# A change to a kernel

A Trainium2 kernel in raw Bass. Each change is traced through the code before it is run; then its result is given, and at the end why.

## The inputs

From the reference program:

~~~python
D_MODEL = 2048
BATCH = 1
SEQ = 512
DEPTH = 2
N_MIXERS = 2
BLOCK = 128
NEG_INF = -1e30
RMS_EPS = 1e-6
FOX_HEAD_DIM = 64
FOX_HEADS = D_MODEL // FOX_HEAD_DIM
FOX_WIDTH = FOX_HEADS * FOX_HEAD_DIM
FOX_IN = 4 * FOX_WIDTH + FOX_HEADS
SWA_HEAD_DIM = 64
SWA_Q_HEADS = D_MODEL // SWA_HEAD_DIM
SWA_KV_HEADS = SWA_Q_HEADS // 8
SWA_GROUP = SWA_Q_HEADS // SWA_KV_HEADS
SWA_WINDOW = 128
SWA_WIDTH = SWA_Q_HEADS * SWA_HEAD_DIM
SWA_KV_WIDTH = SWA_KV_HEADS * SWA_HEAD_DIM
SWA_IN = 2 * SWA_WIDTH + 2 * SWA_KV_WIDTH
ROPE_THETA = 500000.0
ROT_DIM = SWA_HEAD_DIM // 4
N_FOX_LAYERS = (DEPTH + 1) // 2
N_SWA_LAYERS = DEPTH // 2
DEPTH_2 = 1
CHUNK = 64
D_RWKV = D_MODEL // 2
D_HGRN = D_MODEL - D_RWKV
RWKV_HEAD = 64
RWKV_HEADS = D_RWKV // RWKV_HEAD
DECAY_RANK = max(32, int(round(1.8 * D_RWKV ** 0.5 / 32)) * 32)
A_RANK = max(32, int(round(1.8 * D_RWKV ** 0.5 / 32)) * 32)
VRES_RANK = max(32, int(round(1.3 * D_RWKV ** 0.5 / 32)) * 32)
HGRN_EXPAND = 128
def setup_inputs(seed=0):
    out = dict(first_inputs(seed))
    for name, value in second_inputs(seed + 1).items():
        if name != "x":
            out[name + "_2"] = value
    return out
def setup_inputs(seed=0):
    import zlib
    import numpy as np
    out = dict(_drawn_inputs(seed))
    spreads = {}
    factors = {'norm_g': 6.604,
     'swa_sinks': 34.329,
     'final_g': 2.683,
     'w_decay_up_2': 8.0,
     'a0_2': 7.577,
     'a_up_2': 2.82,
     'k_k_2': 45.332,
     'k_a_2': 6.186,
     'ln_x_w_2': 20.57,
     'ln_x_b_2': 47.664,
     'g_norm_w_2': 15.595,
     'ln_b_2': 2.809}
    for name, (base, spread) in spreads.items():
        noise = np.random.default_rng([zlib.crc32(name.encode()), seed]).standard_normal(out[name].shape)
        drawn = base * np.exp(spread * noise) if base else spread * noise
        out[name] = __import__('jax').numpy.asarray(drawn.astype(out[name].dtype))
    for name, factor in factors.items():
        out[name] = (out[name] * factor).astype(out[name].dtype)
    return out
~~~

## The kernel

This version passes the check below. Parts that the changes do not touch are left out, as marked.

~~~python
from contextlib import ExitStack
import numpy as np
import concourse.bass as bass
from concourse import mybir
F32 = mybir.dt.float32
F32R = mybir.dt.float32r
BF16 = mybir.dt.bfloat16
U8 = mybir.dt.uint8
ALU = mybir.AluOpType
ACT = mybir.ActivationFunctionType
AX_X = mybir.AxisListType.X
P = 128
D = 2048
SEQ = 512
TT = SEQ // P
KT = D // P
N = 512
HD = 64
GROUPS = D // N
GH = N // HD
HEADS = D // HD
PAIRS = HEADS // 2
# ... lines 23 to 33 left out
NEG = -1e30
# ... lines 35 to 55 left out
UNITS0 = 8 * PAIRS
# ... lines 57 to 61 left out
def build(nc, a, out):
    with ExitStack() as ctx:
# ... lines 64 to 74 left out
        banks = [ctx.enter_context(nc.psum_tensor(f"bank{b}", [P, N], F32)) for b in range(8)]
        ident = sb("ident", [P, P])
        identb = sb("identb", [P, P], BF16)
        maskb = sb("maskb", [P, 2 * P], BF16)
# ... lines 79 to 84 left out
        class Carve:
            def __init__(self, region, at_=0):
                self.region, self.at = region, at_
            def __call__(self, *shape, dt=F32):
                n = int(np.prod(shape))
                words = n if dt == F32 else (n * 2 + 3) // 4
                v = self.region[:, self.at:self.at + words]
                self.at += words
                assert self.at <= self.region.shape[1], self.at
# ... lines 94 to 101 left out
        dve_step, act_step = sem("dve_step"), sem("act_step")
        class Steps:
            def __init__(self, eng, s):
                self.eng, self.s, self.n = eng, s, 0
            def __call__(self, ins):
                self.n += 1
                ins.then_inc(self.s, 1)
                self.eng.wait_ge(self.s, self.n)
        eps = {e: small[:, 12 + k:13 + k] for k, e in enumerate((RMS_EPS, LN_EPS, GN_EPS, HGRN_EPS))}
        def programs():
# ... lines 112 to 122 left out
            p_at = fx.at
            prob = fx(2, SEQ)
            pt_at = fx.at
            probt = fx(TT, SEQ)
            assert fx.at <= 8704
            fx.at = 8704
            xb = [fx(TT, N) for _ in range(2)]
            probts = [probt, xb[1]]
            scratch = Carve(area, p_at)
            w_f = scratch(KT, HEADS)
            scratch.at = pt_at
            acc, sq = scratch(SEQ), scratch(2, SEQ)
# ... lines 135 to 141 stand in the diff
            rope_at = sx.at - 4 * SEQ
            kdup = sgs[:, 0, :].rearrange("p (t n) -> p t n", t=TT)
            diag = sgs[:, 1, :].rearrange("p (t n) -> p t n", t=TT)
            sx.at = 8704
            qt, sgate = sx(4, SEQ), sx(4, SEQ)
            ropes = [area[:, rope_at + 256 * i:rope_at + 256 * (i + 1)] for i in range(4)]
            cos_, sin_ = sx(TT, ROT), sx(TT, ROT)
            sinkb, nsinkb = small[:, 144:176], small[:, 176:208]
            nmax, rsum, rden, nmax2, esink, den = [stat[:, 8 * i:8 + 8 * i] for i in range(6)]
# ... lines 151 to 166 left out
            s_done, max_ready, p_exp, p_norm = sem("scores"), sem("row_max"), sem("p_exp"), sem("p_normed")
# ... lines 168 to 174 left out
            k_turned, k_out = sem("k_turned"), [sem("k_out_act"), sem("k_out_dve")]
            sink_in, wsink, wsig, wgate, wy = sem("swa_sink_in"), sem("swa_sink"), sem("swa_sigmoid"), sem("swa_gate"), sem("swa_y")
            def gain(layer, kt):
                return gains_t[:, layer, kt:kt + 1] if layer < 2 else small[:, 208 + kt:209 + kt]
            S_BANK, T_BANK, O_BANK = (banks[4], banks[5]), banks[6], banks[7]
# ... lines 180 to 189 left out
            def products(pe, b, lhs_w, act_hi, act_lo, needs):
                for kt in range(KT):
# ... lines 192 to 197 left out
                    for j in range(4):
                        c = slice(j * P, (j + 1) * P)
# ... lines 200 to 214 left out
            def fox_scores(pe, c, k):
                n, e, b = 8 * c + k, k // TT, k % TT
                nk = (b + 1) * P
                bank = S_BANK[n % 2]
# ... lines 219 to 222 left out
                if n >= 2:
                    pe.wait_ge(p_exp, n - 1)
                pe.matmul(bank[:, 0:nk], qz[:, e, b * P:(b + 1) * P], kz[:, e, 0:nk], start=True, stop=False)
                pe.matmul(bank[:, nk - P:nk], identb[:], maskb[:, P:2 * P], start=False, stop=True).then_inc(s_done, 1)
            def fox_turn(pe, c, k):
# ... lines 228 to 231 left out
                for kb in range(k % TT + 1):
                    mm = pe.transpose(T_BANK[:, kb * P:(kb + 1) * P], prob[:, n % 2, kb * P:(kb + 1) * P], ident[:])
# ... lines 234 to 243 left out
            def fox_values(pe, c):
                pe.wait_ge(t_out, 8 * c + 8)
                pe.wait_ge(v_out, c + 1)
                for kb in range(TT):
                    for e in range(2):
                        hs = slice(e * HD, (e + 1) * HD)
                        mm = pe.matmul(O_BANK[hs, kb * P:SEQ], vt[:, kb, hs], probts[e][:, kb, kb * P:SEQ],
                                       start=(kb == 0), stop=(kb == TT - 1))
                        if kb == TT - 1:
# ... lines 253 to 284 left out
            def x_turn_act(act, b, s):
# ... lines 286 to 289 left out
                if s < 2:
                    for cc in (2 * s, 2 * s + 1):
                        kt = 4 * n + cc
                        act.wait_ge(x1_turned, first + kt + 1)
                        act.activation(h_hi[:, kt, :], banks[4 + cc][:], ACT.Copy, scale=gain(layer + 1, kt)
# ... lines 295 to 303 left out
                if n == 3 and s == 5:
                    act.wait_ge(ss_done, layer + 2)
                    act.activation(rb, banks[4][:], ACT.Copy).then_inc(rb_ready, 1)
            def x_turn_dve(dve, b, s):
# ... lines 308 to 317 left out
                if n == 3 and s == 3:
                    dve.wait_ge(x1_sq, first + 16)
                    dve.tensor_reduce(ss4, ssq, AX_X, ALU.add).then_inc(ss_ready, 1)
# ... lines 321 to 327 left out
            def swa_turn_pe(pe, g, part):
                for ct in (2 * part, 2 * part + 1):
                    if part == 0:
                        pe.wait_ge(q_rot, g + 1)
                        pe.wait_ge(p_exp, UNITS0 + 16 * g)
# ... lines 333 to 336 left out
                    for t in range(TT):
                        mm = pe.transpose(S_BANK[ct % 2][:, t * P:(t + 1) * P], qtok[:, t, ct * P:(ct + 1) * P], ident[:])
                    mm.then_inc(q_turned, 1)
                if part == 1:
                    pe.wait_ge(kd_ready, g + 1)
                    pe.wait_ge(t_out, UNITS0 + 16 * g)
                    for t in range(TT):
# ... lines 344 to 367 stand in the diff
                pe.wait_ge(t_out, n)
                if k == 0:
# ... lines 370 to 376 stand in the diff
            def swa_values(pe, g, k):
                n, p, b = UNITS0 + 16 * g + k, k // TT, k % TT
                pe.wait_ge(t_out, n + 1)
                if b == 0:
# ... lines 381 to 393 stand in the diff
                if 1 <= k <= 16:
                    swa_turn(pe, g, k - 1)
            def first_pe(pe):
                pe.wait_ge(zeroed, 1)
                for b in range(RW0):
                    def needs(kt):
# ... lines 400 to 425 left out
                    if b == 0:
                        pe.wait_ge(acc_ready, KT - 1)
                        pe.matmul(T_BANK[:], ones[:], acc, start=True, stop=True).then_inc(ss_done, 1)
# ... lines 429 to 433 left out
            def split_act(act, s):
                if s < TOTAL_SLOTS:
# ... lines 436 to 438 left out
                    act.activation(w_high[:, s % NH, :, :], w_raw[:, s % NR, :, :], ACT.Copy).then_inc(w_hi, 1)
            def fox_step_act(act, c, k):
                n = 8 * c + k
                if k < 8:
                    nk = (k % TT + 1) * P
                    act.wait_ge(max_ready, n + 1)
                    if n >= 2:
                        act.wait_ge(t_done, n - 1)
                    act.activation(prob[:, n % 2, 0:nk], S_BANK[n % 2][:, 0:nk], ACT.Exp, bias=nmax[:, k:k + 1],
                                   accum_out=rsum[:, k:k + 1]).then_inc(p_exp, 1)
                if k == 3:
                    act.wait_ge(v_turned, c + 1)
                    act.activation(vt.rearrange("p t n -> p (t n)"), O_BANK[:], ACT.Copy).then_inc(v_out, 1)
                if 1 <= k <= 8 and k % 2:
                    fox_turn_out(act, c, k - 1)
                if k == 9:
                    act.wait_ge(o_out, c + 1)
                    act.activation(y_hi[:, c, :], gate2[:, c % 2, :], ACT.Copy).then_inc(y_hi_ready, 1)
            def fox_turn_out(eng, c, k):
                n, b = 8 * c + k, k % TT
                eng.wait_ge(t_done, n + 1)
                to = probts[k // TT][:, 0:b + 1, b * P:(b + 1) * P]
                frm = T_BANK[:, 0:(b + 1) * P].rearrange("p (k q) -> p k q", q=P)
                (eng.tensor_copy(to, frm) if eng is nc.vector else eng.activation(to, frm, ACT.Copy)).then_inc(t_out, 1)
# ... lines 463 to 474 stand in the diff
                    act.activation(esink[:, i:i + 2], esink[:, i:i + 2], ACT.Exp).then_inc(wsink, 1)
                if 1 <= k <= 16 and k % 2:
                    swa_turn_out(act, g, k - 1)
                if k >= 5 and k % 4 == 1:
                    p = (k - 5) // 4
                    act.wait_ge(pv_done, HEADS + 16 * g + 4 * p + 4)
# ... lines 481 to 487 stand in the diff
                to, frm = sprobt[:, n % 2, :, 0:nk], two(T_BANK[:], nk)
                (eng.tensor_copy(to, frm) if eng is nc.vector else eng.activation(to, frm, ACT.Copy)).then_inc(t_out, 1)
            def swa_y_act(act, g, p):
                act.wait_ge(wy, 4 * g + p + 1)
                act.activation(y_hi[:, 4 * g + p, :], sgate[:, p, :], ACT.Copy).then_inc(y_hi_ready, 1)
            def swa_y_steps(g, s):
                if g == GROUPS - 1:
                    return {9: (0, 1), 10: (2,), 11: (3,)}.get(s, ())
                return {10: (0,), 11: (1,), 13: (2,), 15: (3,)}.get(s, ())
            def swa_turned_act(act, g):
                if g == 0:
                    act.wait_ge(x1_stored, 16 * GROUPS)
                for ct in (0, 2):
# ... lines 501 to 507 stand in the diff
                act.wait_ge(par_in, 16 * 4)
                for b in range(RW0):
                    g = (b - SWA0) // 2
                    for s in range(BLOCK_SLOTS):
                        if b == 0:
                            for kt in ((0, 1, 2, 3) if s == 0 else (2 * s + 2, 2 * s + 3) if s < 7 else ()):
                                if kt % 2 == 0:
                                    act.wait_ge(x_in[kt // 4], 32)
                                act.activation(h_hi[:, kt, :], x_chan[:, kt, :], ACT.Copy,
# ... lines 517 to 530 left out
                        if b == 1 and s == 0:
                            act.wait_ge(f_abs, 2)
                            act.activation(f1[0:HEADS, :], f1[0:HEADS, :], ACT.Exp, scale=-1.0).then_inc(f_log, 1)
# ... lines 534 to 554 left out
                    if b == 0:
                        act.wait_ge(ss_done, 1)
                        act.activation(rb, T_BANK[:], ACT.Sqrt, bias=eps[RMS_EPS], scale=1.0 / D).then_inc(rb_root, 1)
                    if b == KV:
                        act.wait_ge(rstd_ready, 1)
                        for t in range(TT):
                            act.wait_ge(gemm_done, 4 * b + t + 1)
                            act.activation(kvtok[:, t, :], banks[t][:], ACT.Copy, scale=rstd4[:, t:t + 1]
                                           ).then_inc(bank_free[t], 1)
                    if SWA0 <= b < OUT1 and (b - SWA0) % 2 == 0:
# ... lines 565 to 567 left out
                        for t in (0, 2):
                            act.wait_ge(gemm_done, 4 * b + t + 1)
                            act.activation(qtok[:, t, :], banks[t][:], ACT.Copy, scale=rstd8[:, t:t + 1]
# ... lines 571 to 576 left out
            def fox_step_dve(dve, st, c, k):
                n = 8 * c + k
                if k < 8:
                    nk = (k % TT + 1) * P
                    dve.wait_ge(s_done, n + 1)
                    dve.tensor_reduce(nmax[:, k:k + 1], S_BANK[n % 2][:, 0:nk], AX_X, ALU.max, negate=True
                                      ).then_inc(max_ready, 1)
                if 1 <= k <= 8 and k % 2 == 0:
                    fox_turn_out(dve, c, k - 1)
                if k < 8:
                    dve.wait_ge(p_exp, n + 1)
                    st(dve.reciprocal(rden[:, k:k + 1], rsum[:, k:k + 1]))
                    dve.tensor_scalar(prob[:, n % 2, 0:nk], prob[:, n % 2, 0:nk], rden[:, k:k + 1], None, ALU.mult
# ... lines 590 to 597 left out
            def fox_take(dve, st, c):
# ... lines 599 to 609 left out
                if c:
                    dve.wait_ge(s_done, 8 * c)
                st(dve.tensor_tensor(kz[0:HD, 0, :], banks[2][0:HD, :], rb[0:HD, :], ALU.mult))
                dve.tensor_tensor(kz[HD:P, 1, :], banks[2][HD:P, :], rb[HD:P, :], ALU.mult).then_inc(bank_free[2], 1)
                dve.wait_ge(gemm_done, 4 * c + 4)
                st(dve.scalar_tensor_tensor(qz[0:HD, 0, :], banks[3][0:HD, :], 0.125, rb[0:HD, :], ALU.mult, ALU.mult))
                dve.scalar_tensor_tensor(qz[HD:P, 1, :], banks[3][HD:P, :], 0.125, rb[HD:P, :], ALU.mult, ALU.mult
# ... lines 617 to 620 left out
            def forget_dve(dve, st):
                h = slice(0, HEADS)
# ... lines 623 to 625 left out
                st(dve.tensor_scalar(f0[h, :], f0[h, :], b_f[h, :], None, ALU.add))
# ... lines 627 to 632 left out
                dve.tensor_tensor_scan(f_c[h, :], f3[h, :], f2[h, :], 0.0, ALU.mult, ALU.add).then_inc(fc_ready, 1)
            def rope(dve, st, x, heads):
                x1, x2 = x[:, :, :, 0:ROT], x[:, :, :, ROT:2 * ROT]
                cs = cos_.unsqueeze(2).broadcast_to([P, TT, heads, ROT])
                sn = sin_.unsqueeze(2).broadcast_to([P, TT, heads, ROT])
                v = [r[:, 0:TT * heads * ROT].rearrange("p (t h r) -> p t h r", t=TT, h=heads) for r in ropes]
                st(dve.tensor_tensor(v[0], x1, cs, ALU.mult))
                st(dve.tensor_tensor(v[1], x2, sn, ALU.mult))
                st(dve.tensor_tensor(v[2], x2, cs, ALU.mult))
# ... lines 642 to 658 stand in the diff
                    dve.wait_ge(p_exp, n + 1)
                    dve.wait_ge(wsink, n - UNITS0 + 1)
                    st(dve.tensor_tensor(den[:, i], rsum[:, i], esink[:, i], ALU.add))
                    st(dve.reciprocal(rden[:, i], den[:, i]))
                    dve.tensor_tensor(sprob[:, n % 2, :, 0:nk], sprob[:, n % 2, :, 0:nk],
                                      rden[:, i].unsqueeze(2).broadcast_to([P, 2, nk]), ALU.mult).then_inc(p_norm, 1)
            def swa_turned_dve(dve, g):
                if g == 0:
                    dve.wait_ge(x1_stored, 16 * GROUPS)
                for ct in (1, 3):
# ... lines 669 to 675 stand in the diff
                dve.tensor_tensor(sgate[:, p, :], sgate[:, p, :], o_raw[:, p, :], ALU.mult).then_inc(wy, 1)
                dve.wait_ge(y_hi_ready, KT + 4 * g + p + 1)
                dve.tensor_tensor(y_lo[:, 4 * g + p, :], sgate[:, p, :], y_hi[:, 4 * g + p, :].bitcast(F32), ALU.subtract
                                  ).then_inc(y_lo_ready, 1)
            def first_dve(dve, st):
                st(dve.memset(ones[:], 1.0))
                st(dve.memset(kz, 0.0))
                st(dve.memset(qz, 0.0))
                st(dve.memset(qz[HD:HD + 1, 0, :], 1.0))
# ... lines 685 to 689 left out
                st(dve.tensor_scalar(nsinkb, sinkb, -1.0, None, ALU.mult))
                for s in range(1, LEAD):
                    split_dve(dve, s)
                for b in range(RW0):
                    g = (b - SWA0) // 2
                    for s in range(BLOCK_SLOTS):
                        if b == 0:
                            for kt in ((0, 1, 2, 3) if s == 0 else (2 * s + 2, 2 * s + 3) if s < 7 else ()):
# ... lines 698 to 701 left out
                                if kt:
# ... lines 703 to 705 left out
                                    dve.tensor_tensor(acc, acc, sq[:, kt % 2, :], ALU.add).then_inc(acc_ready, 1)
# ... lines 707 to 717 left out
                            x_turn_dve(dve, b, s)
                        if SWA0 <= b <= OUT1:
                            if b == SWA0 and s == 0:
                                dve.wait_ge(rope_in, 32)
                                for t in range(TT):
                                    dve.wait_ge(bank_free[t], KV + 1)
# ... lines 724 to 730 stand in the diff
                                for k in swa_steps(g, s):
                                    swa_step_dve(dve, st, g, k)
                            elif g >= 1:
                                if s == 0:
                                    for p in range(4):
                                        dve.wait_ge(wsig, 4 * (g - 1) + p + 1)
# ... lines 737 to 742 left out
                        if s == BLOCK_SLOTS - 1:
                            if b < OUT0:
                                fox_take(dve, st, b)
                            elif OUT0 <= b < KV or b >= OUT1:
                                n = b - (OUT0 if b < KV else OUT1)
                                dve.wait_ge(res_in[n % 2], 16 * (n // 2 + 1 + 2 * (b >= OUT1)))
                                for t in range(TT):
                                    dve.wait_ge(gemm_done, 4 * b + t + 1)
                                    to = xb[n % 2][:, t, :]
                                    dve.tensor_tensor(to, banks[t][:], to, ALU.add).then_inc(bank_free[t], 1)
                            elif b >= SWA0 and (b - SWA0) % 2 == 0:
                                for t in (1, 3):
                                    dve.wait_ge(gemm_done, 4 * b + t + 1)
                                    dve.tensor_scalar(qtok[:, t, :], banks[t][:], rstd8[:, t:t + 1], None, ALU.mult
# ... lines 757 to 761 left out
                                rope(dve, st, qtok.rearrange("p t (h d) -> p t h d", h=GH), GH).then_inc(q_rot, 1)
                                if g:
                                    dve.wait_ge(k_turned, g)
                                dve.tensor_copy(kdup.rearrange("p t (h d) -> p t h d", h=2),
                                                kvtok[:, :, g * HD:(g + 1) * HD].unsqueeze(2).broadcast_to([P, TT, 2, HD])
# ... lines 767 to 782 left out
            def first_pool(pool):
# ... lines 784 to 786 left out
                pool.dma_start(sinkb, a["sinks"].broadcast_to([P, HEADS])).then_inc(par_in, 16)
# ... lines 788 to 790 left out
                pool.dma_start(xb[0], x_rows[:, :, 0:N]).then_inc(res_in[0], 16)
                pool.wait_ge(fc_ready, 1)
                for c in range(PAIRS):
                    if c:
                        pool.wait_ge(s_done, 8 * c)
                    pool.dma_start(kz[HD:HD + 1, 0, :], f_c[2 * c:2 * c + 1, :]).then_inc(fc_in, 16)
                    pool.dma_start(kz[0:1, 1, :], f_c[2 * c + 1:2 * c + 2, :]).then_inc(fc_in, 16)
                pool.wait_ge(pv_done, HEADS)
                pool.dma_start(xb[1], x_rows[:, :, N:2 * N]).then_inc(res_in[1], 16)
                for n in range(GROUPS):
                    for t in range(TT):
                        pool.wait_ge(bank_free[t], OUT0 + n + 1)
                    pool.dma_start(x1_rows[:, :, n * N:(n + 1) * N], xb[n % 2]).then_inc(x1_stored, 16)
                    if n < 2:
# ... lines 805 to 807 left out
                        pool.dma_start(xb[n], x_rows[:, :, (n + 2) * N:(n + 3) * N]).then_inc(res_in[n], 16)
                pool.wait_ge(x1_stored, 16 * GROUPS)
                pool.wait_ge(y_lo_ready, 2 * KT)
                for n in range(2):
                    pool.dma_start(xb[n], x1_rows[:, :, n * N:(n + 1) * N]).then_inc(res_in[n], 16)
                second_params(pool)
                for n in range(GROUPS):
                    for t in range(TT):
                        pool.wait_ge(bank_free[t], OUT1 + n + 1)
                    pool.dma_start(x2_rows[:, :, n * N:(n + 1) * N], xb[n % 2]).then_inc(x1_stored, 16)
                    if n < 2:
# ... lines 819 to 821 left out
                        pool.dma_start(xb[n], x1_rows[:, :, (n + 2) * N:(n + 3) * N]).then_inc(res_in[n], 16)
# ... lines 823 to 836 left out
            assert hc.at <= 8192
            ho, hqe = hi_, hf
            x3 = mb[:, 0:8192].rearrange("p (t n) -> p t n", t=TT)
            hc.at = 8192
            t_at = hc.at
# ... lines 842 to 847 left out
            xr = [mb[:, t_at + TT * N * i:t_at + TT * N * (i + 1)].rearrange("p (t n) -> p t n", t=TT) for i in range(2)]
            gb = [mb[:, t_at + 2 * TT * N + N * i:t_at + 2 * TT * N + N * (i + 1)] for i in range(2)]
# ... lines 850 to 855 left out
            par_end = rc_.at
            ar, bt, kt_ = rc_(NCH, 2, P), rc_(SEQ), rc_(SEQ)
            vtm, btm, ktm = rc_(TT, P), rc_(TT, P), rc_(TT, P)
            ln_at = rc_.at
# ... lines 860 to 921 left out
            D_BANK = banks[7]
# ... lines 923 to 946 left out
            C_BANK = {name: banks[b] for name, b, _ in CHUNK if b}
            C_SEM = {"pe": c_pe, "act": c_act, "dve": c_dve}
            def c_count(who, name):
                names = [x for x, bank, eng in CHUNK if (bank if who == "pe" else eng == who)]
# ... lines 951 to 964 left out
            def keep_where(dve, to, mask, frm):
                dve.sem_inc(held, 1)
                return dve.copy_predicated(to, mask, frm)
            def turn4(pe, bank, x):
                for t in range(TT):
                    mm = pe.transpose(bank[:, t * P:(t + 1) * P], x[:, t * P:(t + 1) * P], ident[:])
                return mm
            def rw_pe(pe, u, k):
                s, cols = u % 2, slice(u * P, (u + 1) * P)
                if ("rw", k) in D_USES:
                    d_claim(pe, "rw", u, k)
                if k in (0, 1):
                    if u == 0:
                        pe.wait_ge(wa_ready, 2)
                    rank = slice(k * RANK, (k + 1) * RANK)
# ... lines 980 to 998 left out
            def chunk_pe(pe, u, i):
                if i < 4:
# ... lines 1001 to 1007 left out
                    tk = slice(i * P, (i + 1) * P)
                    for half, x in enumerate((bt, kt_)):
                        for h in range(2):
                            hs = slice(h * HD, (h + 1) * HD)
                            mm = pe.matmul(C_BANK[f"G{2 * i + h}"][:, 2 * P * half:2 * P * (half + 1)], x[hs, tk],
                                           ar[hs, i, :, :].rearrange("p x t -> p (x t)"), start=True, stop=True)
                            if half:
                                mm.then_inc(c_pe, 1)
                elif i < 13:
                    lv, part = FIRST_LEVEL + (i - 4) // 3, (i - 4) % 3
                    for p in range(2):
# ... lines 1019 to 1027 left out
                        elif part == 1:
                            c_wait(pe, "act", u, f"X{lv}{p}")
                            to = halves(four(C_BANK[f"W{lv}{p}"][:]), lv)[0]
                            for q in mats:
                                mm = pe.matmul(to[:, q % 4], m8[:, q, 0:P], halves(xw, lv)[0][:, q], start=True, stop=True)
                        else:
                            c_wait(pe, "act", u, f"W{lv}{p}")
                            to = halves(four(C_BANK[f"T{lv}{p}"][:]), lv)[1]
                            for q in mats:
                                mm = pe.matmul(to[:, q % 4], xw[:, q, :], halves(xt, lv)[1][:, q], start=True, stop=True)
# ... lines 1038 to 1040 left out
                elif i % 3 == 1:
# ... lines 1042 to 1044 left out
                    for h in range(2):
                        hs = slice(h * HD, (h + 1) * HD)
                        mm = pe.matmul(C_BANK[f"U{c}"][:, hs], xt[:, 2 * c + h, :], r0s[:, hs], start=True, stop=True)
                    mm.then_inc(c_pe, 1)
                elif i % 3 == 2:
# ... lines 1050 to 1055 left out
                    bank = C_BANK[f"O{c}"]
                    pe.matmul(bank[:, 0:P], ar[:, c, 1, :], stbd, start=True, stop=False)
                    for h in range(2):
                        hs = slice(h * HD, (h + 1) * HD)
                        pe.matmul(bank[:, hs], m8[:, 2 * c + h, P:2 * P], us[:, hs], start=False, stop=False)
                        mm = pe.matmul(bank[:, hs], m8[:, 2 * c + h, 3 * P:4 * P], vtm[:, c, hs], start=False, stop=(h == 1))
                    mm.then_inc(c_pe, 1)
                    bank = C_BANK[f"S{c}"]
                    pe.matmul(bank[:, 0:P], btm[:, c, :], us, start=True, stop=False)
                    pe.matmul(bank[:, 0:P], ktm[:, c, :], vtm[:, c, :], start=False, stop=True).then_inc(c_pe, 1)
# ... lines 1066 to 1069 left out
            def chunk_r(pe, u, c):
                if c == 0:
                    c_wait(pe, "dve", u - 1, f"S{NCH - 1}")
                bank = C_BANK[f"R{c}"]
                pe.matmul(bank[:, 0:P], ar[:, c, 0, :], stbd, start=True, stop=False)
                for h in range(2):
                    hs = slice(h * HD, (h + 1) * HD)
                    mm = pe.matmul(bank[:, hs], m8[:, 2 * c + h, 2 * P:3 * P], vtm[:, c, hs], start=False, stop=(h == 1))
                mm.then_inc(c_pe, 1)
            def hg_pe(pe, h, m):
# ... lines 1080 to 1084 left out
                if 8 <= m < 16:
# ... lines 1086 to 1089 left out
                    to, frm = four(D_BANK[:]), four(rhs)
                    if lv < LEVELS:
                        to, frm = halves(to, lv)[1], halves(frm, lv)[1]
                    for c in range(NCH):
                        mm = pe.matmul(to[:, c], lhs[:, c * P:(c + 1) * P], frm[:, c], start=True, stop=True)
# ... lines 1095 to 1145 left out
            def rw_act(act, st, u, k):
# ... lines 1147 to 1161 left out
                if k == 3:
                    act.wait_ge(cc_ready, 3 * u + 3)
                    act.activation(em, cc, ACT.Exp, scale=EXP_HALF).then_inc(exps_ready, 1)
                    act.activation(ea, ea, ACT.Exp, scale=-EXP_HALF).then_inc(exps_ready, 1)
                    act.activation(gexp[:, s, :], gexp[:, s, :], ACT.Exp, scale=-EXP_HALF).then_inc(exps_ready, 1)
                if k == 4:
                    act.wait_ge(kk_norm, u + 1)
                    act.activation(ep, cc, ACT.Exp, scale=-EXP_HALF).then_inc(exps_ready, 1)
                if k in (5, 7, 8):
                    d_wait(act, "rw", u, k)
                    to = {5: vtm, 7: btm, 8: ktm}[k]
                    act.activation(to.rearrange("p t n -> p (t n)"), D_BANK[:], ACT.Copy).then_inc(d_free, 1)
                if k in (7, 8):
                    to, frm = ((bt, kk), (kt_, ksh))[k - 7]
                    act.activation(to, frm, ACT.Copy).then_inc(copies_ready, 1)
                if 9 <= k < END:
                    chunk_act(act, u, k - 9)
                if k == END + 1:
                    act.wait_ge(o_var, u + 1)
                    act.activation(oroot, ovar, ACT.Sqrt, bias=eps[GN_EPS], scale=1.0 / HD).then_inc(o_root, 1)
# ... lines 1182 to 1184 left out
                if k == END + 4:
                    act.wait_ge(y_rw, u + 1)
                    to = zs_split[:, s, :]
                    if u == UNITS - 1:
                        act.wait_ge(w_free, SLOT0[OUT2] + 1)
                        to = h_hi[:, KT - 2, :]
                    act.activation(to, vs[:, s, :], ACT.Copy).then_inc(y_rw_hi, 1)
            def chunk_act(act, u, i):
                if 4 <= i < 13 and (i - 4) % 3 < 2:
                    lv, part = FIRST_LEVEL + (i - 4) // 3, (i - 4) % 3
                    for p in range(2):
                        name = f"{'XW'[part]}{lv}{p}"
                        c_wait(act, "pe", u, name)
                        to, frm = xw[:, 4 * p:4 * p + 4, :], four(C_BANK[name][:])
                        if part:
                            to, frm = halves(to, lv)[0], halves(frm, lv)[0]
                        act.activation(to, frm, ACT.Copy).then_inc(c_act, 1)
                if i == 11 or i >= 15 and i % 3 == 0:
                    c = 0 if i == 11 else (i - 12) // 3
                    c_wait(act, "pe", u, f"R{c}")
                    act.activation(r0s, C_BANK[f"R{c}"][:, 0:P], ACT.Copy).then_inc(c_act, 1)
                if i >= 13 and i % 3 == 2:
                    c = (i - 13) // 3
                    c_wait(act, "pe", u, f"O{c}")
                    act.activation(o_tm[:, c, :], C_BANK[f"O{c}"][:, 0:P], ACT.Copy).then_inc(c_act, 1)
            def hg_act(act, st, h, m):
                if m == 0:
# ... lines 1212 to 1215 left out
                    act.activation(hitm, D_BANK[:], ACT.Copy).then_inc(d_free, 1)
                if m == 1:
                    act.activation(hkd, hz, ACT.Sigmoid).then_inc(h_sig, 1)
                if m in (2, 4):
                    act.wait_ge(h_lf, 2 * h + m // 2)
                    st(act.activation(hl, hl, ACT.Exp, scale=-1.0))
                    act.activation(hl, hl, ACT.Ln, bias=1.0).then_inc(h_ln, 1)
                if m == 6:
                    level_exp(act, h, 0)
                    act.wait_ge(h_b, h + 1)
                    act.activation(hqe, hb, ACT.Exp).then_inc(h_exp, 1)
                    act.activation(hkd, hkd, ACT.Exp).then_inc(h_exp, 1)
                    act.activation(hgl, hgl, ACT.Exp).then_inc(h_exp, 1)
# ... lines 1229 to 1231 left out
                if m == 17:
                    d_wait(act, "hg", h, 17)
                    act.activation(hkdtm, D_BANK[:], ACT.Copy).then_inc(d_free, 1)
                if 18 <= m < 22:
                    c = m - 18
                    act.wait_ge(h_s, 5 * h + c + 2)
                    act.activation(ho[:, c * P:(c + 1) * P], D_BANK[:, 0:P], ACT.Copy).then_inc(h_o, 1)
# ... lines 1239 to 1242 left out
                if m == 25:
                    act.wait_ge(y_h, h + 1)
                    to = hkdtm_split
                    if h == UNITS - 1:
                        act.wait_ge(w_free, SLOT0[OUT2] + 1)
                        to = h_hi[:, KT - 1, :]
                    act.activation(to, hz, ACT.Copy).then_inc(y_h_hi, 1)
            def level_exp(act, h, lv):
                act.wait_ge(h_dif, 14 * h + 2 * lv + 2)
                e = (he, hl)[lv % 2]
                act.activation(e, e, ACT.Exp).then_inc(h_lexp, 1)
            def bounds_act(act):
                act.wait_ge(lb_dv, 1)
                act.activation(lbc[:, :, 1], lbc[:, :, 0], ACT.Exp).then_inc(lb_ex, 1)
# ... lines 1257 to 1281 left out
            def rw_take(dve, st, u, b):
# ... lines 1283 to 1298 left out
                for j, to in enumerate((rsh, ksh, vs[:, s, :], zs[:, s, :])):
                    dve.scalar_tensor_tensor(to, scr[:, j, :], mu[:, u, j:j + 1], raw[:, j, 1:SEQ + 1], ALU.mult, ALU.add
                                             ).then_inc(sh_ready, 1)
            def wa_take(dve, st):
# ... lines 1303 to 1307 left out
                dve.scalar_tensor_tensor(wa, scr[:, 0, :], wa_mu, raw[:, 0, 1:SEQ + 1], ALU.mult, ALU.add
                                         ).then_inc(wa_ready, 1)
            def bounds_dve(dve, st):
# ... lines 1311 to 1315 left out
                dve.tensor_scalar(lbc[:, :, OML], lbc[:, :, LB], -1.0, 1.0, ALU.mult, ALU.add).then_inc(lb_dv, 1)
                dve.tensor_scalar(lbc[:, :, LLB], lbc[:, :, LB], LB_FLOOR, LB_SCALE, ALU.max, ALU.mult).then_inc(lb_dv, 1)
                dve.wait_ge(lb_ex, 3)
                st(dve.tensor_scalar(lbc[:, :, LLB], lbc[:, :, LLB], -float(np.log(LB_SCALE)), None, ALU.add))
            def rw_dve(dve, st, u, k):
# ... lines 1321 to 1328 left out
                if k == 1:
# ... lines 1330 to 1332 left out
                    st(dve.tensor_tensor_scan(c3, reset, cs_, 0.0, ALU.mult, ALU.add))
# ... lines 1334 to 1376 left out
                if k == END + 1:
                    st(dve.tensor_tensor(f3, o3, o3, ALU.mult))
                    dve.tensor_reduce(ovar, f3, AX_X, ALU.add).then_inc(o_var, 1)
# ... lines 1380 to 1419 left out
            def hg_take(dve, st, h, b):
                if h:
                    dve.wait_ge(y_h_st, 32 * h)
                for j, to in enumerate((hqs, hf, hi_, hz)):
                    dve.wait_ge(gemm_done, done(b, j))
                    dve.tensor_tensor(to, banks[j][:], rb, ALU.mult).then_inc(bank_free[j], 1)
# ... lines 1426 to 1442 left out
            def hg_dve(dve, st, h, m):
# ... lines 1444 to 1474 left out
                if 8 <= m < 16:
                    d_wait(dve, "hg", h, m)
                    lv, to, frm = m - 8, att, four(D_BANK[:])
                    if lv < LEVELS:
                        to, frm = halves(to, lv)[1], halves(frm, lv)[1]
                    keep_where(dve, to, level_mask(lv), frm).then_inc(d_free, 1)
# ... lines 1481 to 1519 left out
            def second_dve(dve, st):
# ... lines 1521 to 1554 left out
                for t in range(TT):
                    dve.wait_ge(ln_mid, t + 2)
                    st(dve.tensor_tensor(x3[:, t, :], x3[:, t, :], ln_w, ALU.mult))
                    dve.tensor_tensor(x3[:, t, :], x3[:, t, :], ln_b, ALU.add).then_inc(ln_ready, 1)
# ... lines 1559 to 1567 left out
            def second_params(pool):
                for to, frm in ((up, "rw_up"), (reset, "reset"), (par, "rw_par"), (mu, "rw_mu"), (wa_mu, "wa_mu"),
                                (hpar, "hg_par"), (bones, "bones"), (small[:, 208:224], "final_gt")):
                    pool.dma_start(to, a[frm]).then_inc(rp_in, 16)
            def sub_inverses(pool, u):
# ... lines 1573 to 1586 left out
                for k in range(SUB - 1):
# ... lines 1588 to 1592 left out
                    pool.tensor_tensor(yb[:, 0:k + 1, k + 1:SUB], yb[:, 0:k + 1, k + 1:SUB], yt[:, 0:k + 1, k + 1:SUB],
                                       ALU.add).then_inc(inv_step, 1)
# ... lines 1595 to 1600 left out
            def second_pool(pool):
# ... lines 1602 to 1630 left out
                for n in range(GROUPS):
# ... lines 1632 to 1634 left out
                    pool.dma_start(xr[n % 2], x2_rows[:, :, n * N:(n + 1) * N]).then_inc(x2_in[n % 2], 16)
                    pool.dma_start(gb[n % 2], a["final_g"][:, n * N:(n + 1) * N].broadcast_to([P, N])).then_inc(x2_in[n % 2], 16)
# ... lines 1637 to 1659 left out
        def _(sp):
            for to, frm in ((ident[:], "ident"), (identb[:], "identb"), (maskb[:], "maskb"), (small[:, 12:16], "eps"),
                            (tril4[:], "tril4"), (lmaskt[:], "lmaskt")):
                sp.dma_start(to, a[frm]).then_inc(consts_in, 16)
# ... lines 1664 to 1682 left out
def kernel(**inputs):
# ... lines 1684 to 1696 left out
        blocks(np.concatenate(pair, axis=2).reshape(D, -1)), blocks(x["fox_w_out"][0]),
# ... lines 1698 to 1718 left out
    later, earlier = np.arange(P)[:, None], np.arange(P)[None, :]
# ... lines 1720 to 1724 left out
    maskb = np.where(np.concatenate([earlier > later, earlier <= later], axis=1), 0.0, NEG).astype(ml_dtypes.bfloat16)
# ... lines 1726 to 1758 left out
~~~

## The check

Each version is built for the chip and then run in the instruction-level simulator with its race detector on. The run must end, and the outputs must be finite and agree with the reference within bounds. A version can fail by a data race, a semaphore race, a deadlock, NaN or inf, wrong values, a read of memory that it has not written, or a refusal by the build. The simulator fills memory that was never written with NaN and refuses most reads of bytes that still belong to an earlier tile.

## Change 1, to the kernel above

~~~diff
--- before.py
+++ after.py
@@ -135,7 +135,8 @@
             scratch.at = pt_at
             f0, f1, f2, f3 = [scratch(SEQ) for _ in range(4)]
             sx = Carve(area, SEQ)
-            kvtok, kzs, qtok = sx(TT, N), sx(2, SEQ), sx(TT, N)
+            kvtok, kzs, qtok = sx(TT, N), sx(SEQ), sx(TT, N)
+            sx.at += SEQ
             o_raw = qtok.rearrange("p t n -> p (t n)").rearrange("p (c s) -> p c s", c=4)
             sprob, sprobt, sgs = sx(2, 2, 2 * P), sx(2, 2, 2 * P), sx(2, SEQ)
             assert sx.at <= 8704
@@ -344,24 +345,27 @@
                         mm = pe.transpose(T_BANK[:, t * P:(t + 1) * P], kdup[:, t, :], ident[:])
                     mm.then_inc(k_turned, 1)
             def keys(b):
-                return max(b - 1, 0) * P, min(b + 1, 2) * P
+                return max(b - 1, 0) * P, (b + 1) * P
+            def count(b):
+                return min(b + 1, 2) * P
             def two(x, nk):
                 return x.rearrange("p (e n) -> p e n", e=2)[:, :, 0:nk]
             def swa_scores(pe, g, k):
-                n, p, b = UNITS0 + 16 * g + k, k // TT, k % TT
-                k0, nk = keys(b)
-                bank = S_BANK[n % 2]
+                n, p = UNITS0 + 16 * g + k, k // TT
                 if k == 0:
                     for o in (*q_out, *k_out):
                         pe.wait_ge(o, (2 if o in q_out else 1) * (g + 1))
-                else:
-                    pe.wait_ge(p_exp, n - 1)
-                for e in range(2):
-                    pe.matmul(bank[:, 2 * P * e:2 * P * e + nk], qt[:, p, b * P:(b + 1) * P], kzs[:, e, k0:k0 + nk],
-                              start=True, stop=False)
-                    mm = pe.matmul(bank[:, 2 * P * e:2 * P * e + nk], identb[:], maskb[:, 2 * P - nk:2 * P],
-                                   start=False, stop=True)
-                mm.then_inc(s_done, 1)
+                pe.wait_ge(p_exp, n)
+                def to(b, e):
+                    return S_BANK[e][:, 2 * P * (b % 2):2 * P * (b % 2) + keys(b)[1] - keys(b)[0]]
+                for b in (k % TT, k % TT + 1):
+                    k0, k1 = keys(b)
+                    for e in range(2):
+                        pe.matmul(to(b, e), identb[:], maskb[:, 2 * P - k1 + k0:2 * P], start=True, stop=False)
+                    for e in range(2):
+                        hs = slice(e * HD, (e + 1) * HD)
+                        pe.matmul(to(b, e), qt[hs, p, b * P:(b + 1) * P], kzs[hs, k0:k1], start=False, stop=True
+                                  ).then_inc(s_done, 1)
             def swa_turn(pe, g, k):
                 n, b = UNITS0 + 16 * g + k, k % TT
                 pe.wait_ge(p_norm, n + 1)
@@ -370,7 +374,7 @@
                     for o in k_out:
                         pe.wait_ge(o, g + 1)
                 for e in range(2):
-                    for kb in range(keys(b)[1] // P):
+                    for kb in range(count(b) // P):
                         c = slice(2 * P * e + kb * P, 2 * P * e + (kb + 1) * P)
                         mm = pe.transpose(T_BANK[:, c], sprob[:, n % 2, e, kb * P:(kb + 1) * P], ident[:])
                 mm.then_inc(t_done, 1)
@@ -381,13 +385,13 @@
                     pe.wait_ge(o_out, PAIRS + 4 * g + p)
                 vg = slice(4 * HD + g * HD, 4 * HD + (g + 1) * HD)
                 for e in range(2):
-                    for kb in range(keys(b)[1] // P):
+                    for kb in range(count(b) // P):
                         mm = pe.matmul(O_BANK[e * HD:(e + 1) * HD, b * P:(b + 1) * P], kvtok[:, keys(b)[0] // P + kb, vg],
                                        sprobt[:, n % 2, e, kb * P:(kb + 1) * P], start=(kb == 0),
-                                       stop=(kb == keys(b)[1] // P - 1))
+                                       stop=(kb == count(b) // P - 1))
                 mm.then_inc(pv_done, 1)
             def swa_step_pe(pe, g, k):
-                if k < 16:
+                if k < 16 and k % 2 == 0:
                     swa_scores(pe, g, k)
                 if k >= 2:
                     swa_values(pe, g, k - 2)
@@ -463,12 +467,12 @@
             def swa_step_act(act, g, k):
                 n, p, b = UNITS0 + 16 * g + k, k // TT, k % TT
                 if k < 16:
-                    nk = keys(b)[1]
+                    nk = count(b)
                     i = 2 * (n % 4)
-                    act.wait_ge(max_ready, n + 1)
+                    act.wait_ge(max_ready, n + 2 - n % 2)
                     act.wait_ge(t_done, n - 1)
                     for e in range(2):
-                        ins = act.activation(sprob[:, n % 2, e, 0:nk], S_BANK[n % 2][:, 2 * P * e:2 * P * e + nk], ACT.Exp,
+                        ins = act.activation(sprob[:, n % 2, e, 0:nk], S_BANK[e][:, 2 * P * (n % 2):2 * P * (n % 2) + nk], ACT.Exp,
                                              bias=nmax2[:, i + e:i + e + 1], accum_out=rsum[:, i + e:i + e + 1])
                     ins.then_inc(p_exp, 1)
                     act.wait_ge(sink_in, n - UNITS0 + 1)
@@ -481,7 +485,7 @@
                     act.activation(o_raw[:, p, :], O_BANK[:], ACT.Copy).then_inc(o_out, 1)
             def swa_turn_out(eng, g, k):
                 n, b = UNITS0 + 16 * g + k, k % TT
-                nk = keys(b)[1]
+                nk = count(b)
                 eng.wait_ge(t_done, n + 1)
                 if n - UNITS0 >= 2:
                     eng.wait_ge(pv_done, HEADS + n - UNITS0 - 1)
@@ -501,7 +505,7 @@
                     act.wait_ge(q_turned, 4 * g + ct + 1)
                     act.activation(qt[:, ct, :], S_BANK[0][:], ACT.Copy).then_inc(q_out[0], 1)
                 act.wait_ge(k_turned, g + 1)
-                act.activation(kzs[0:HD, 0, :], T_BANK[0:HD, :], ACT.Copy).then_inc(k_out[0], 1)
+                act.activation(kzs[0:HD, :], T_BANK[0:HD, :], ACT.Copy).then_inc(k_out[0], 1)
             def first_act(act):
                 for s in range(LEAD):
                     split_act(act, s)
@@ -642,17 +646,26 @@
                 st(dve.tensor_tensor(v[3], x1, sn, ALU.mult))
                 st(dve.tensor_tensor(x1, v[0], v[1], ALU.subtract))
                 return dve.tensor_tensor(x2, v[2], v[3], ALU.add)
+            def swa_max(dve, st, g, k):
+                n, p, b = UNITS0 + 16 * g + k, k // TT, k % TT
+                i = slice(2 * (n % 4), 2 * (n % 4) + 2)
+                h = slice(GH * g + 2 * p, GH * g + 2 * p + 2)
+                for e in range(2):
+                    dve.wait_ge(s_done, UNITS0 + 2 * (n - UNITS0) + e + 1)
+                    c = 2 * (n % 4) + e
+                    scores = S_BANK[e][:, 2 * P * (b % 2):2 * P * (b % 2) + count(b)]
+                    st(dve.tensor_reduce(nmax[:, c:c + 1], scores, AX_X, ALU.max, negate=True))
+                dve.tensor_tensor(nmax2[:, i], nmax[:, i], nsinkb[:, h], ALU.min).then_inc(max_ready, 1)
+                dve.wait_ge(max_ready, n + 1)
+                dve.tensor_tensor(esink[:, i], nmax2[:, i], sinkb[:, h], ALU.add).then_inc(sink_in, 1)
             def swa_step_dve(dve, st, g, k):
                 n, p, b = UNITS0 + 16 * g + k, k // TT, k % TT
                 i = slice(2 * (n % 4), 2 * (n % 4) + 2)
                 if k < 16:
-                    nk = keys(b)[1]
-                    h = slice(GH * g + 2 * p, GH * g + 2 * p + 2)
-                    dve.wait_ge(s_done, n + 1)
-                    st(dve.tensor_reduce(nmax[:, i], two(S_BANK[n % 2][:], nk), AX_X, ALU.max, negate=True))
-                    dve.tensor_tensor(nmax2[:, i], nmax[:, i], nsinkb[:, h], ALU.min).then_inc(max_ready, 1)
-                    dve.wait_ge(max_ready, n + 1)
-                    dve.tensor_tensor(esink[:, i], nmax2[:, i], sinkb[:, h], ALU.add).then_inc(sink_in, 1)
+                    nk = count(b)
+                if k < 16 and k % 2 == 0:
+                    swa_max(dve, st, g, k)
+                    swa_max(dve, st, g, k + 1)
                 if 1 <= k <= 16 and k % 2 == 0:
                     swa_turn_out(dve, g, k - 1)
                 if k < 16:
@@ -669,7 +682,7 @@
                     dve.wait_ge(q_turned, 4 * g + ct + 1)
                     dve.tensor_copy(qt[:, ct, :], S_BANK[1][:]).then_inc(q_out[1], 1)
                 dve.wait_ge(k_turned, g + 1)
-                dve.tensor_copy(kzs[HD:P, 1, :], T_BANK[HD:P, :]).then_inc(k_out[1], 1)
+                dve.tensor_copy(kzs[HD:P, :], T_BANK[HD:P, :]).then_inc(k_out[1], 1)
             def swa_y_dve(dve, g, p):
                 dve.wait_ge(o_out, PAIRS + 4 * g + p + 1)
                 dve.wait_ge(wgate, 4 * g + p + 1)
@@ -724,7 +737,6 @@
                                 rope(dve, st, kvtok[:, :, 0:4 * HD].rearrange("p t (h d) -> p t h d", h=GROUPS), GROUPS
                                      ).then_inc(krope, 1)
                                 dve.wait_ge(krope, 1)
-                                st(dve.memset(kzs, 0.0))
                             if (b - SWA0) % 2 == 1 and b < OUT1:
                                 if s == 1:
                                     swa_turned_dve(dve, g)
~~~

### Trace

1. Hunks in order:
   - `kzs` shrinks from `sx(2, SEQ)` to `sx(SEQ)`, with `sx.at += SEQ`.
   - `keys` returns an end instead of a width, and `count` gives the width.
   - `swa_scores` issues two units per even k. The banks are chosen by head `e` and the column halves by `b % 2`, and `s_done` rises by 2 per unit.
   - `swa_turn`, `swa_values` and `swa_turn_out` use `count`.
   - `swa_step_act` reads `S_BANK[e]` at `2 * P * (n % 2)` and waits `max_ready, n + 2 - n % 2`.
   - The two `kzs` copies lose an index.
   - New `swa_max` runs twice at even k.
   - The `kzs` memset is removed.

2. Space and layout. The old `kzs` took 2·512 = 1024 words. The new one takes 512, and `sx.at` skips 512 more. `qtok`, `sprob`, `sgs` and `rope_at` keep their addresses.

3. Is `kzs` written before it is read, without the memset? ACT writes `kzs[0:HD, :]` and DVE writes `kzs[HD:P, :]`, together 128 partitions by 512 words. At k = 0 PE waits for every `q_out` and `k_out`. The scores read `kzs[hs, k0:k1]` with `k1` at most 512. The removed `st` carried a wait on its own memset only, and `krope` is still waited for. Nothing unwritten is read.

4. Shapes of the scores. For b = 0, `keys` = (0, 128), so the output is 128 wide and the mask is `maskb[:, 128:256]`. For b = 1 it is (0, 256) and for b = 3 (256, 512), 256 wide, with mask `[0:256]`. b even writes columns 0.. and b odd writes 256..512. `S_BANK[e]` therefore holds both units of one head, at most 2 KiB. The operands start at partition 0 or 64 on both sides, which are legal row-tile starts.

5. Does `start=True` for b odd spoil b even? The PSUM page of the Trainium skill says that the first matmul clears written bits over the whole bank, not data. In each bank the even unit's mask and score products are both issued before the odd unit's mask, and matmuls complete in program order. The even sums keep their data, and the odd columns start afresh. Adding the score after −1e30 leaves the masked value as before. The values hold.

6. Do different row tiles write one bank at once? The e = 0 scores (rows 0-63) go to `S_BANK[0]` and the e = 1 scores (rows 64-127) to `S_BANK[1]`. The masks use all rows, overlapping either tile's rows. Those TensorE writes are kept apart.

7. `s_done` values. `UNITS0` = 128. First pair: unit 128 gives 129 (e0) and 130 (e1), and unit 129 gives 131 and 132. `swa_max` waits `UNITS0 + 2 * (n - UNITS0) + e + 1`, which is 129, 130, 131, 132. Middle, unit 136: 145 and 146. Last, unit 383: 128 + 510 + 2 = 640, equal to 128 + 2·256. The counts match. The printed pool waits on `s_done` need at most 120.

8. `p_exp` and `max_ready`. PE waits `p_exp >= n` at even k, so every earlier exp is over before either bank is rewritten. ACT at n = 128 waits `max_ready >= 130`, and at 129 also 130. Both maxima of the pair are over before ACT reads, so ACT and DVE do not meet in the S banks.

9. Could these waits form a cycle? At group step k = 2 (n = 130), PE needs exp 129. That needs `max_ready` 130, given by DVE at step 0, and `t_done` 128, already reached by fox. At k = 4, exp 131 needs `t_done` 130, from turn 129 in PE step 2. That turn needs `p_norm` of unit 129 from DVE step 1, before DVE reaches step 2's norm. At the end, k = 14 issues the last pair and steps 15 to 17 issue none. No cycle appears in the printed order.

10. Statistic slots. `swa_max` for k + 1 writes slot (n + 1) % 4, last used by unit n − 3. The scores of n + 1 required `p_exp >= n`, so that exp is over, and the DVE use of its `den` lies earlier in program order with its `wsink` wait. Each reduce passes through `st` before `nmax` is read. The slots close.

11. Does DVE read an S bank while PE writes it? For n = 128, PE issues, without a wait between them: mask S0, mask S1, score S0 (inc to 129), score S1 (inc to 130), then for b = 1 mask S0 columns 256:512, mask S1, score S0, score S1. DVE waits only for 129 and runs `dve.tensor_reduce(nmax[:, c:c + 1], scores, AX_X, ALU.max, negate=True)` on `S_BANK[0][:, 0:128]`. Its e = 1 reduce starts at 130 on `S_BANK[1][:, 0:128]`. The unit-129 products are still to be written to both banks.

12. Does any line order the two? PE's next `p_exp` wait comes only at k = 2, and `max_ready` is not waited for by PE here. The bytes are disjoint (columns 0:128 against 256:512), but all four quadrants and the bank are the same. The PSUM page of the Trainium skill says that a TensorE write and a VectorE read on one bank and quadrant collide even at disjoint columns, and that software must order them by bank. The old code gave the unit a whole bank and one increment after its last matmul. The same overlap recurs for every pair: for n = 136 DVE starts at 145 while unit 137 is pending. Only the odd unit's second reduce, after the pair's final increment, is free of it.

13. Remaining places: `two` still serves `swa_turn_out`, and `count` yields 128 or 256 as the old width did. `T_BANK` and `O_BANK` ordering is unaltered.

14. Weighing: values, counts, space and deadlock checks close. The unordered PE write and DVE read of one S bank stands from the first pair onward, and PE continues straight into it. The forecast is a PSUM bank conflict, with the residual chance that a checker compares bytes only.

Verdict before the run: it fails with a data race (chance of passing: 14 in 100).

### Result

The version failed with a data race.

~~~text
PsumBankConflict: PSUM bank conflict (core 0): DVE READ(bank4) and the earlier PE WRITE(bank4) both use PSUM bank 4, partitions 0-31, and nothing orders them: the earlier instruction is PE instruction #5162 and engine DVE is only synchronized with PE instructions through #5160.
Prior Instruction I-7192 :  PE Matmult out=[dt.float32@bank4_set+256:[[512, 128], [1, 256]]] in=[dt.bfloat16@maskb_set:[[256, 128], [1, 256]], dt.bfloat16@identb_set:[[128, 128], [1, 128]]] start_tensor_calc=True stop_tensor_calc=False tile_size=(128, 128) tile_position=(0, 0) 
Current Instruction I-22920 : DVE TensorReduce wait:S[scores]>=129 out=[dt.float32@stat_set:[[82, 128], [1, 1]]] in=[dt.float32@bank4_set:[[512, 128], [1, 128]]] op=AluOpType.max axis=AxisListType.X negate=True  update:S[dve_step]++1
~~~

## Trying a fix

Steps 11 and 12 found it: bank4 is `S_BANK[0]`, the DVE TensorReduce waits for scores >= 129, and PE #5162 is the odd unit's mask at +256. Each reduce must wait for the pair's last write to its own bank.

~~~diff
--- before.py
+++ after.py
@@ -652,5 +652,5 @@
                 h = slice(GH * g + 2 * p, GH * g + 2 * p + 2)
                 for e in range(2):
-                    dve.wait_ge(s_done, UNITS0 + 2 * (n - UNITS0) + e + 1)
+                    dve.wait_ge(s_done, UNITS0 + 2 * (n - n % 2 - UNITS0) + e + 3)
                     c = 2 * (n % 4) + e
                     scores = S_BANK[e][:, 2 * P * (b % 2):2 * P * (b % 2) + count(b)]
~~~

For units 128 and 129 the reduces now wait for 131 on `S_BANK[0]` and 132 on `S_BANK[1]`, each the pair's last write there; unit 383 still ends at 640. PE issues all four score products before any further wait, so no cycle arises. PE rewrites a bank only after `p_exp`, which follows both maxima. The remaining risk is a second fault in a left-out line or in the new row tiles. Chance of passing: 88 in 100.

The patched version passed the check.

The run confirms that waiting for 131 and 132 cures the fault; the patched version was not run on a chip. Each reduce waits only for the pair's last write to its own bank. It gives up the even unit's maxima beside the odd unit's products in that bank. The forecast's "unit 383 still ends at 640" is false: the last unit is 191, ending at 256. No left-out line hid a second fault.

## Why change 1 failed

The PSUM page of the Trainium skill sets the rule by bank and quadrant, not by address. Before the change each unit had its own bank and one increment after its last matmul, so any count that let the reduce start covered the whole bank. On a chip the overlap would be harmful when the accesses coincide: the skill page records error 1004 and wrong read data.

The trace in hindsight. The forecast before the first run was right, and steps 11 and 12 decided it.

Step 2 is false where it says that `qtok` keeps its address. `sx.at += SEQ` stands after the line that carves `qtok`, so `qtok` and its view `o_raw` lie 512 words lower and the gap follows them; `sprob`, `sgs` and `rope_at` do stay. The patched version has the same layout and passed, so this did no harm.

Step 7 is false: "Last, unit 383: 128 + 510 + 2 = 640". With four groups of 16 the last unit is 191, giving 128 + 126 + 2 = 256, equal to 128 + 2·64.

Step 12 is false in "Only the odd unit's second reduce": the odd unit's first reduce, waiting for 131, reads bank 4 while the one remaining score matmul writes bank 5, so it is free too. The patch keeps such an overlap only for the even unit's first reduce, which now waits for 131 and reads bank 4.

The result settles step 14's doubt about a checker that "compares bytes only". Step 9 rests partly on `swa_steps`, whose body is left out; the patched version's run shows no deadlock there.

To carry over. When a change puts two units' outputs into halves of one PSUM bank, check that the reader's semaphore count covers every matmul that PE issues into the bank and quadrants it reads before PE next waits for that reader, because disjoint columns do not separate a PE write from a VectorE read.
